# A change to a kernel

A Trainium2 kernel in Tile. Each change is traced through the code before it is run; then its result is given, and at the end why.

## The inputs

From the reference program:

~~~python
D_MODEL = 2048
BATCH = 1
SEQ = 256
DEPTH = 2
GRID_W = 64
CTX_LEN = 256
MIX = D_MODEL
N_MIXERS = 4
BR = MIX // N_MIXERS
S5_GSIZE = 16
S5_GROUPS = BR // S5_GSIZE
S5_STATE = 64
HY_ORDER = 2
HY_EMB = 33
HY_BANDS = (HY_EMB - 1) // 2
HY_FFN = 64
HY_SHORT = 3
HY_FAST_DECAY = 0.3
HY_SLOW_DECAY = 1.5
HY_TARGET = 1e-2
RET_HEADS = 4
RET_DK = BR // RET_HEADS
RET_DV = BR // RET_HEADS
RET_CHUNK = 128
GLA_HEADS = 4
GLA_KW = BR // 2
GLA_DK = GLA_KW // GLA_HEADS
GLA_DV = BR // GLA_HEADS
GLA_LR = 16
GLA_TAU = 16.0
GLA_CHUNK = 64
ROPE_BASE = 10000.0
EPS = 1e-6
SEGMENTS = (
    ('s5_u', BR), ('s5_g', BR),
    ('hy_x', 3 * BR), ('hy_g', BR),
    ('ret_q', RET_HEADS * RET_DK), ('ret_k', RET_HEADS * RET_DK), ('ret_v', BR), ('ret_g', BR),
    ('gla_q', GLA_KW), ('gla_k', GLA_KW), ('gla_v', BR), ('gla_lr', 2 * GLA_LR), ('gla_g', BR),
)
SEG_NAMES = tuple(name for name, _ in SEGMENTS)
IN_W = sum(size for _, size in SEGMENTS)
F32 = jnp.float32
~~~

The reference program's inputs, by name, type and shape:

~~~text
x: float32 [1, 256, 2048]
c: float32 [1, 2048]
ctx: float32 [1, 256, 2048]
c_ctx: float32 [2048]
norm_w: float32 [2, 2048]
ada_w: float32 [2, 2048, 6144]
ada_b: float32 [2, 6144]
w_in: float32 [2, 2048, 6688]
w_out: float32 [2, 2048, 2048]
s5_a_re: float32 [2, 2, 32, 64]
s5_a_im: float32 [2, 2, 32, 64]
s5_log_dt: float32 [2, 2, 32]
s5_b_re: float32 [2, 2, 32, 64, 16]
s5_b_im: float32 [2, 2, 32, 64, 16]
s5_c_re: float32 [2, 2, 32, 16, 64]
s5_c_im: float32 [2, 2, 32, 16, 64]
s5_d: float32 [2, 512]
s5_glu_w: float32 [2, 512, 512]
s5_glu_b: float32 [2, 512]
hy_conv_w: float32 [2, 3, 1536]
hy_conv_b: float32 [2, 1536]
hy_w1: float32 [2, 33, 64]
hy_b1: float32 [2, 64]
hy_f1: float32 [2, 64]
hy_w2: float32 [2, 64, 64]
hy_b2: float32 [2, 64]
hy_f2: float32 [2, 64]
hy_w3: float32 [2, 64, 64]
hy_b3: float32 [2, 64]
hy_f3: float32 [2, 64]
hy_w4: float32 [2, 64, 2048]
hy_bias: float32 [2, 2, 512]
ret_norm_w: float32 [2, 512]
gla_gate_w: float32 [2, 2, 16, 256]
gla_gate_b: float32 [2, 2, 256]
gla_norm_w: float32 [2, 512]
final_norm_w: float32 [2048]
~~~

## The kernel

This version passes the check below. Parts that the changes do not touch are left out, as marked.

~~~python
import math
from contextlib import ExitStack
import numpy as np
import concourse.bass as bass
import concourse.tile as tile
from concourse import mybir
from concourse._compat import with_exitstack
F32 = mybir.dt.float32
F32R = mybir.dt.float32r
I32 = mybir.dt.int32
AF = mybir.ActivationFunctionType
OP = mybir.AluOpType
PSUM = bass.MemoryType.PSUM
DRAM = bass.MemoryType.DRAM
D = 2048
KT = D // 128
IN_W = 6688
LC = 256
T = 512
OFF = {'s5_u': 0, 's5_g': 512, 'hy_x': 1024, 'hy_g': 2560, 'ret_q': 3072, 'ret_k': 3584, 'ret_v': 4096,
       'ret_g': 4608, 'gla_q': 5120, 'gla_k': 5376, 'gla_v': 5632, 'gla_lr': 6144, 'gla_g': 6176}
EPS = 1e-6
MAGIC = 12582912.0
# ... lines 24 to 28 left out
PI = float(np.nextafter(np.float32(math.pi), np.float32(0)))
def constants():
    f8 = np.float64
    c = {}
    c['ident'] = np.eye(128)
    c['ones'] = np.ones((128, 128))
    m = np.arange(256, dtype=f8)
    w = 2 * np.pi * (m + 0.5) / 512
# ... lines 37 to 59 left out
    for h in range(4):
        g = 1.0 - 2.0 ** (-5.0 - h)
        d = s[None, :] - s[:, None]
        ll = g ** np.abs(d) + (d == 0)
        cl = g ** (256 + d) + g ** (256 - d)
        rm[h, 0] = ll.reshape(2, 128, 256).transpose(1, 0, 2)
        rm[h, 1] = cl.reshape(2, 128, 256).transpose(1, 0, 2)
    c['rmask'] = rm * 128 ** -0.5
    inv = 10000.0 ** (-np.arange(32, dtype=f8) / 32)
    pos = np.arange(256)
    al = np.concatenate([(pos // 64)[:, None] * inv, (pos % 64)[:, None] * inv], axis=-1)
    ac = pos[:, None] * (10000.0 ** (-np.arange(64, dtype=f8) / 64))
    ang = np.concatenate([ac, al], 0).T
    c['rope'] = np.stack([np.concatenate([np.cos(ang)] * 2, 0), np.concatenate([-np.sin(ang), np.sin(ang)], 0)], 1)
    sm = np.ones((128, 512))
    sm[:, ::64] = 0
    c['smask'] = sm
    s64 = np.arange(64)
    gm = np.stack([s64[:, None] <= s64[None, :], s64[:, None] >= s64[None, :]], 1)
    c['qidx'] = np.broadcast_to(np.arange(64, dtype=f8), (128, 64))
    md = np.zeros((128, 16))
    for q in range(4):
        md[q * 32:q * 32 + 16] = np.eye(16)
    c['mdiag'] = md
    c = {k: np.ascontiguousarray(v, dtype=np.float32) for k, v in c.items()}
    c['gmask'] = np.ascontiguousarray(np.concatenate([gm, gm], 0).astype(np.int32))
    return c
STAGES = (0, 1, 2, 4, 6, 8)
GRP, GRP0 = 4, 2
MARK = lambda label: None
LAST = ['']
def mark(label):
    LAST[0] = label
    MARK(label)
class Net:
    def __init__(self, ctx, tc, I, C):
        self.tc, self.nc, self.I, self.C = tc, tc.nc, I, C
        nc = tc.nc
        self.kp = ctx.enter_context(tc.tile_pool(name="kp", bufs=1))
        self.sm = ctx.enter_context(tc.tile_pool(name="sm", bufs=2))
        self.tp = ctx.enter_context(tc.tile_pool(name="tp", bufs=2))
        self.ps = ctx.enter_context(tc.tile_pool(name="ps", bufs=4, space=PSUM))
        self.dr = ctx.enter_context(tc.tile_pool(name="dr", bufs=2, space=DRAM))
        self.wp = ctx.enter_context(tc.tile_pool(name="wp", bufs=4))
        self.hp = ctx.enter_context(tc.tile_pool(name="hp", bufs=32))
        kp = self.kp
        self.K = {}
        for k in ('ident', 'ones', 'qidx', 'mdiag', 'gmask'):
            a = C[k]
            t = kp.tile(list(a.shape), I32 if k == 'gmask' else F32, name="c_" + k)
            nc.scalar.dma_start(t, a)
            self.K[k] = t
        self.eps = kp.tile([128, 1], F32, name="eps")
        nc.vector.memset(self.eps, EPS)
        self.hpi = kp.tile([128, 1], F32, name="hpi")
        nc.vector.memset(self.hpi, math.pi / 2)
        self.bg = iter(())
        self.cur = 'A'
    def t2(self):
        return self.tp.tile([128, 512], F32, name="m" + self.cur, tag="m" + self.cur, bufs=NM[self.cur])
    def trt(self):
        return self.tp.tile([128, 512], F32, name="tr", tag="tr", bufs=NTR)
    def hs(self, dt=F32R):
        return self.hp.tile([128, 512], dt, name="hs", tag="hs", bufs=32)
    def const2(self, ap):
        t = self.t2()
        n = 1
        for d in ap.shape[1:]:
            n *= d
        v = t[:ap.shape[0], :n]
        if len(ap.shape) > 2:
            ap = ap.rearrange("p a b -> p (a b)")
        self.nc.scalar.dma_start(v, ap)
        return v
    def pm(self):
        return self.ps.tile([128, 512], F32, name="p" + self.cur, tag="p" + self.cur, bufs=2)
    def pj(self):
        return self.ps.tile([128, 512], F32, name="pj", tag="pj", bufs=3)
    def cp(self, out, in_, eng='s'):
        if eng == 's':
            self.nc.scalar.copy(out, in_)
        elif eng == 'v':
            self.nc.vector.tensor_copy(out, in_)
        else:
            self.nc.gpsimd.tensor_copy(out, in_)
    def tt(self, out, a, b, op, eng='v'):
        (self.nc.vector if eng == 'v' else self.nc.gpsimd).tensor_tensor(out, a, b, op=op)
    def mul(self, out, a, b, eng='v'):
        self.tt(out, a, b, OP.mult, eng)
    def add(self, out, a, b, eng='v'):
        self.tt(out, a, b, OP.add, eng)
    def sub(self, out, a, b, eng='v'):
        self.tt(out, a, b, OP.subtract, eng)
    def stt(self, out, in0, scalar, in1, op0=OP.mult, op1=OP.add):
        self.nc.vector.scalar_tensor_tensor(out, in0, scalar, in1, op0=op0, op1=op1)
    def mm(self, out, lhsT, rhs, start=True, stop=True):
        self.nc.tensor.matmul(out, lhsT, rhs, start=start, stop=stop)
    def tr(self, out, in_):
        p = in_.shape[0]
        self.nc.tensor.transpose(out, in_, self.K['ident'][:p, :p])
    def reduce_2pi(self, r, x, n):
        nc = self.nc
        nc.vector.tensor_scalar(n, x, 1.0 / (2 * math.pi), MAGIC, op0=OP.mult, op1=OP.add)
        nc.vector.tensor_scalar(n, n, MAGIC, None, op0=OP.subtract)
        self.stt(r, n, -C1, x)
        self.stt(r, n, -C2, r)
        self.stt(r, n, -C3, r)
        nc.vector.tensor_scalar(r, r, PI, -PI, op0=OP.min, op1=OP.max)
    def exp_acc(self, out, x, n, r, ni):
        nc = self.nc
        nc.vector.tensor_scalar(out, x, -104.0, 89.0, op0=OP.max, op1=OP.min)
        x = out
        nc.vector.tensor_scalar(n, x, 1.0 / math.log(2.0), MAGIC, op0=OP.mult, op1=OP.add)
        nc.vector.tensor_scalar(n, n, MAGIC, -127.0, op0=OP.subtract, op1=OP.max)
        nc.vector.tensor_scalar(n, n, 128.0, None, op0=OP.min)
        self.stt(r, n, -L1, x)
        self.stt(r, n, -L2, r)
        nc.vector.tensor_scalar(out, r, 1.0 / 5040, None, op0=OP.mult)
        for k in (720, 120, 24, 6, 2, 1):
            self.stt(out, out, 1.0 / k, r, op0=OP.add, op1=OP.mult)
        nc.vector.tensor_scalar(n, n, 127.0, None, op0=OP.add)
        self.cp(ni, n, 'v')
        nc.vector.tensor_scalar(ni, ni, 23, None, op0=OP.logical_shift_left)
        self.stt(out, out, 1.0, ni.bitcast(F32), op0=OP.add, op1=OP.mult)
    def rsqrt_mean(self, r, ss, n, c0=0, g=1):
        r, ss = (x.rearrange("p (g c) -> p g c", g=g)[:, :, c0:] for x in (r, ss))
        self.nc.scalar.activation(r, ss, AF.Sqrt, bias=self.eps[:r.shape[0]], scale=1.0 / n)
        self.nc.vector.reciprocal(r, r)
    VEC = {'norm_w': (0, 16), 'glu_b': (16, 4), 'conv_w': (20, 36), 'conv_b': (56, 12), 'hy_bias': (68, 8),
           'ret_norm': (76, 4), 'gla_norm': (80, 4), 'gate_b': (84, 4)}
    def vectors(self, i):
        nc, I = self.nc, self.I
        rows = self.t2()[:, :128]
        src = {'norm_w': I['norm_w'][i], 'glu_b': I['s5_glu_b'][i], 'conv_w': I['hy_conv_w'][i].rearrange("a b -> (a b)"),
               'conv_b': I['hy_conv_b'][i], 'hy_bias': I['hy_bias'][i].rearrange("a b -> (a b)"),
               'ret_norm': I['ret_norm_w'][i], 'gla_norm': I['gla_norm_w'][i],
               'gate_b': I['gla_gate_b'][i].rearrange("a b -> (a b)")}
        for k, (o, n) in self.VEC.items():
            nc.scalar.dma_start(rows[o:o + n], src[k].rearrange("(n p) -> n p", p=128))
        p = self.pm()
        self.tr(p[:, :88], rows[:88])
        v = self.sm.tile([128, 88], F32, name="vec")
        self.cp(v, p[:, :88])
        return v
    def gla(self, i, v, qd, kd_, vd, lrs, lat_only, y_cb):
        mark(f'gla{i}')
        nc, K = self.nc, self.K
        pl = self.pm()
# ... lines 208 to 222 left out
        for ct in range(2):
# ... lines 224 to 227 left out
            for a in range(2):
                nc.sync.dma_start(vt[a].rearrange("p (t c) -> p t c", t=2),
                                  vd[a * 256:(a + 1) * 256, ct * 256:(ct + 1) * 256].rearrange("(t p) c -> p t c", p=128))
            vv = lambda t, h2: vt[t // 2][:, (t % 2) * 256 + h2 * 128:(t % 2) * 256 + (h2 + 1) * 128]
            QS, KS, QI, SLOT = {}, {}, {}, {}
            for d in range(2):
# ... lines 234 to 243 left out
                if d == 0:
                    nc.vector.tensor_tensor_scan(b, smask, m, initial=0.0, op0=OP.mult, op1=OP.add)
                else:
                    nc.vector.tensor_tensor_scan(b[:, ::-1], smask, m[:, ::-1], initial=0.0, op0=OP.mult, op1=OP.add)
                bv = b.rearrange("p (c t) -> p c t", t=64)
                ref, last = (31, 63) if d == 0 else (32, 0)
# ... lines 250 to 259 left out
                dec = self.sm.tile([128, 8], F32, name="dec")
# ... lines 261 to 271 left out
                S = [self.t2(), self.t2()]
# ... lines 273 to 291 left out
            ss = self.sm.tile([128, 8], F32, name="gss")
            o = {}
            for t in tts:
# ... lines 295 to 301 left out
                for h2 in range(2):
                    for d in range(2):
                        for c2 in range(2):
                            cs = slice(c2 * 64, (c2 + 1) * 64)
                            nc.vector.copy_predicated(bd[cs, d, h2, cs], K['gmask'][cs, d, :], pav[h2][cs, d, :])
                at = self.t2()
                atv = at[:, :256].rearrange("p (h t) -> p h t", h=2)
# ... lines 309 to 311 left out
                for h2 in range(2):
                    po = self.pm()
                    hs = slice(h2 * 64, (h2 + 1) * 64)
                    hc = slice(0, 128)
                    todo = [(c2, 2 * t + c2, d) for c2 in range(2) for d in range(2) if 2 * t + c2 in SLOT[d]]
                    self.mm(po[:, hc], atv[:, h2, :], vv(t, h2), start=True, stop=not todo)
                    for n, (c2, c, d) in enumerate(todo):
                        self.mm(po[c2 * 64:(c2 + 1) * 64, hc], QI[d][hs, c * 64:(c + 1) * 64], SLOT[d][c][hs],
                                start=False, stop=n == len(todo) - 1 or todo[n + 1][0] != c2)
                    o[t, h2] = oo[:, (t % 2) * 256 + h2 * 128:(t % 2) * 256 + (h2 + 1) * 128]
                    self.norm_part(po[:, hc], o[t, h2], ss[:, h2 * 4 + t:h2 * 4 + t + 1])
# ... lines 323 to 325 left out
    def norm_part(self, po, o, ss):
        j = self.sm.tile([128, 128], F32, name="junk")
        self.nc.scalar.activation(j, po, AF.Square, accum_out=ss)
        self.cp(o, po)
    def norm_out(self, o, r, lo, h, y_cb):
        p = self.pm()
        for n, x in enumerate(o):
            self.nc.vector.tensor_scalar(x, x, r[:, n:n + 1], None, op0=OP.mult)
            self.tr(p[:, lo + n * 128:lo + (n + 1) * 128], x)
        y_cb(h, p)
    def ret(self, qd, kd, vd, lat_only, y_cb):
        mark(f'ret{int(lat_only)}')
        nc = self.nc
        cosT, sinT = self.t2(), self.t2()
# ... lines 340 to 343 left out
        for h in range(4):
            qk = []
            for xd, lo in ((qd, lat), (kd, 0)):
# ... lines 347 to 352 left out
                self.add(x[:, lo:], x[:, lo:], sw[:, lo:])
                qk.append(x)
            q, k = qk
            vt = self.t2()
# ... lines 357 to 369 left out
            ss = self.sm.tile([128, 4], F32, name="rss")
            po = self.pm()
            for t in tts:
                src = [('cc', 0), ('cc', 1)] if t < 2 else [('cl', 0), ('cl', 1), ('ll', 0), ('ll', 1)]
                for n, (key, s) in enumerate(src):
                    s4 = s + (2 if key == 'll' else 0)
                    self.mm(po[:, t * 128:(t + 1) * 128], att[key][:, s * 256 + (t % 2) * 128:s * 256 + (t % 2 + 1) * 128],
# ... lines 377 to 389 left out
    def hy_filters(self, i):
        nc, I, K = self.nc, self.I, self.K
        mark(f'hyf{i}')
        sv = self.sm.tile([128, 6], F32, name="hyv", bufs=1)
# ... lines 394 to 418 left out
        nc, I, K = self.nc, self.I, self.K
# ... lines 420 to 471 left out
    def hy_conv(self, v, ct, p, lat_only):
        nc = self.nc
        wo, bo = self.VEC['conv_w'][0], self.VEC['conv_b'][0]
        w = [v[:, wo + j * 12 + ct:wo + j * 12 + ct + 1] for j in range(3)]
        x = self.trt()
        n = 256 if lat_only else 512
        nc.scalar.activation(x[:, :n], p[:, :n], AF.Identity, bias=v[:, bo + ct:bo + ct + 1], scale=w[1])
        xs, pv = (a[:, :n].rearrange("p (s t) -> p s t", t=256) for a in (x, p))
        self.stt(xs[:, :, 1:], pv[:, :, :-1], w[0], xs[:, :, 1:])
        self.stt(xs[:, :, :-1], pv[:, :, 1:], w[2], xs[:, :, :-1])
        return x
    def hyena(self, i, v, kfd, xd, lat_only, y_cb):
# ... lines 484 to 494 left out
        for o in range(2):
            for s in range(ns):
# ... lines 497 to 510 left out
                Y = {}
# ... lines 512 to 553 left out
    def cmul(self, orr, oi, ar, ai, br, bi, t1, t2, eng=('v', 'v')):
        e0, e1 = eng
        self.mul(orr, ar, br, e0)
        self.mul(t1, ai, bi, e0)
        self.sub(orr, orr, t1, e0)
        self.mul(oi, ar, bi, e1)
        self.mul(t2, ai, br, e1)
        self.add(oi, oi, t2, e1)
    def s5_params(self, i):
        mark(f's5par{i}')
        nc, I, K = self.nc, self.I, self.K
        P = {}
# ... lines 566 to 569 left out
        ld = self.sm.tile([32, 2], F32, name="s5ld", bufs=1)
# ... lines 571 to 576 left out
        sa, sb, sc = (self.t2().rearrange("p (k g) -> p k g", g=32) for _ in range(3))
        a_re, a_im, dt, lam, mag, th, r, n, sn, cs, den, t1, co_re, co_im, nr, t8 = (sa[:, k] for k in range(16))
        prm = self.sm.tile([128, 2, 32], F32, name="s5prm", bufs=1)
# ... lines 580 to 593 left out
        nc.scalar.activation(cs, t1, AF.Sin, scale=-1.0, bias=self.hpi)
        nc.vector.tensor_scalar(t1, r, 8.0, None, op0=OP.mult)
        self.reduce_2pi(ph, t1, n)
        pr, pi = sb[:, 0:9], sc[:, 0:9]
        nc.vector.memset(pr[:, 0], 1.0)
        nc.vector.memset(pi[:, 0], 0.0)
        self.mul(pr[:, 1], mag, cs)
        self.mul(pi[:, 1], mag, sn)
        for m in (1, 2, 4):
            b = lambda x: x[:, m:m + 1].to_broadcast([128, m, 32])
            ta, tc = sb[:, 9:9 + m], sc[:, 9:9 + m]
            self.cmul(pr[:, m + 1:2 * m + 1], pi[:, m + 1:2 * m + 1], pr[:, 1:m + 1], pi[:, 1:m + 1], b(pr), b(pi), ta, tc)
        nc.vector.tensor_scalar(nr, pr[:, 1], 1.0, None, op0=OP.subtract)
# ... lines 607 to 618 left out
        py, px = (self.t2().rearrange("p (r g t) -> p r g t", r=2, t=8) for _ in range(2))
        lo, hi = slice(0, 64), slice(64, 128)
        for ri, w in ((0, pr), (1, pi)):
            up = lambda h, s: w[h, s].rearrange("p t g -> p g t")
            self.cp(py[lo, ri], up(lo, slice(0, 8)), 'v')
            self.cp(py[hi, ri], up(hi, slice(7, None, -1)), 'v')
# ... lines 625 to 632 left out
        cbr = self.sm.tile([128, 33, 16], F32, name="cbr", bufs=1)
        cbi = self.sm.tile([128, 33, 16], F32, name="cbi", bufs=1)
        nc.vector.memset(cbr[:, 32], 0.0)
        nc.vector.memset(cbi[:, 32], 0.0)
        bc = lambda x: x[:, :, None].to_broadcast([128, 32, 16])
        g3 = lambda x: x.rearrange("p (g i) -> p g i", i=16)
        t3, t4 = self.t2(), self.t2()
        self.cmul(cbr[:, :32], cbi[:, :32], g3(braw[0]), g3(braw[1]), bc(co_re), bc(co_im), g3(t3), g3(t4))
        P['cb'] = (cbr, cbi)
        dq = self.sm.tile([128, 8], F32, name="s5d", bufs=1)
# ... lines 643 to 649 left out
        for k in ('s5_c_re', 's5_c_im'):
# ... lines 651 to 659 left out
            self.cp(y, p)
            P['c'].append(y.rearrange("p (g o) -> p g o", o=16))
        return P
    def s5_gen(self, i, P, hb):
        mark(f's5gen{i}')
        nc, K = self.nc, self.K
        g0 = hb * 4
        gs = slice(g0, g0 + 4)
        v4 = lambda x: x.rearrange("p (g o t) -> p g o t", g=4, o=16)
        bo = lambda x: x[:, gs, :, None].to_broadcast([128, 4, 16, 8])
        bt = lambda x: x[:, gs, None, :].to_broadcast([128, 4, 16, 8])
        ta, tb = self.t2(), self.t2()
        wr, wi, xr, xi = (self.t2() for _ in range(4))
# ... lines 673 to 702 left out
        self.add(kcv[:, 7], kcv[:, 7], pv[0][:, 0])
        self.stt(kcv[:, 7], K['mdiag'], P['dq'][:, hb:hb + 1], kcv[:, 7])
        kd = self.dr.tile([128, 240], F32, name="kd")
        nc.sync.dma_start(kd, kc[:, :240])
        M = self.t2()
        for q in range(4):
            src = bass.AP(tensor=kd.tensor, offset=kd.offset + q * 32 * 240, ap=[[240, 16], [16, 8], [1, 128]])
            nc.sync.dma_start(M[:, q * 128:(q + 1) * 128], src)
        Ws = []
        for x in (xr, xi):
# ... lines 713 to 716 left out
            self.cp(w, p)
            Ws.append(w)
        t1, snp, rho = (self.t2() for _ in range(3))
        ang, cs = t1[:, :256], t1[:, 256:]
        sn = snp[:, :256]
        v = lambda x: x.rearrange("p (g q) -> p g q", q=64)
        self.mul(v(ang), K['qidx'][:, None, :].to_broadcast([128, 4, 64]), P['ph'][:, gs, None].to_broadcast([128, 4, 64]), 'g')
        self.reduce_2pi(ang, ang, snp[:, 256:])
        nc.scalar.activation(sn, ang, AF.Sin)
        nc.scalar.activation(ang, ang, AF.Abs)
        nc.scalar.activation(cs, ang, AF.Sin, scale=-1.0, bias=self.hpi)
        nc.gpsimd.tensor_scalar(snp[:, 256:], sn, -1.0, 0.0, op0=OP.mult, op1=OP.add)
        rv = rho.rearrange("p (r g q) -> p r g q", r=2, q=64)
        for r in range(2):
# ... lines 731 to 733 left out
    def s5_run(self, u, G, lat_only, y):
        mark(f's5run{int(lat_only)}')
        nc = self.nc
        p = self.pm()
        for q in range(4):
            uq = u[:, q * 64:(q + 1) * 64]
            ur = uq.rearrange("p (s c) -> p s c", s=2)[:, :, ::-1]
            for ri in range(2):
# ... lines 742 to 744 left out
                self.mm(o[64:].rearrange("p (s c) -> p s c", s=2), w[:, 64:], ur)
        r2 = lambda x: x.rearrange("p (r f) -> p r f", r=2)
        csb = G['cs'][:, None, :].to_broadcast([128, 2, 256])
        snb = r2(G['snp'])
# ... lines 749 to 753 left out
        c = self.t2()
        nc.vector.tensor_tensor_scan(c, G['rho'], a, initial=0.0, op0=OP.mult, op1=OP.add)
        self.mul(r2(a), r2(c), csb)
        self.mul(r2(b), r2(c)[:, ::-1], snb, 'g')
# ... lines 758 to 766 left out
        py = self.pm()
# ... lines 768 to 783 left out
    def s5_store_u(self, ud):
        def f(ct, p):
            x = self.trt()
            self.cp(x.rearrange("p (t q) -> p t q", t=8)[:, ::-1], p.rearrange("p (q t) -> p t q", t=8))
            self.nc.sync.dma_start(ud[ct * 8:(ct + 1) * 8].rearrange("g (i t) q -> (g i) (t q)", t=8), x)
        return f
    def s5_mix(self, i, P, v, ud, lat_only, y_cb):
        nc, I = self.nc, self.I
        nq = 32 if lat_only else 64
        yd = self.dr.tile([32, 128, nq], F32, name=f"yd{i}", bufs=1)
        for b in range(4):
            U = self.t2()
            nc.sync.dma_start(U.rearrange("p (g q) -> p g q", g=8), ud[b * 8:(b + 1) * 8].rearrange("g p q -> p g q"))
            y = self.t2()
            for h in range(2):
                G = self.s5_gen(i, P, 2 * b + h)
                self.s5_run(U[:, h * 256:(h + 1) * 256], G, lat_only, y[:, h * 4 * nq:(h + 1) * 4 * nq])
            nc.sync.dma_start(yd[b * 8:(b + 1) * 8].rearrange("g p q -> p g q"), y[:, :8 * nq].rearrange("p (g q) -> p g q", g=8))
        mark(f's5glu{i}')
        g = []
        n = 8 * nq
        gb = self.VEC['glu_b'][0]
        for ct in range(4):
            y = self.t2()
            nc.sync.dma_start(y[:, :n], yd[ct * 8:(ct + 1) * 8].rearrange("g (o t) q -> (g o) (t q)", t=8))
            nc.scalar.activation(y[:, :n], y[:, :n], AF.Gelu_apprx_tanh)
            g.append(y)
        w = []
        for k in range(4):
            x = self.t2()
            nc.sync.dma_start(x, I['s5_glu_w'][i, k * 128:(k + 1) * 128])
            w.append(x)
        for ct in range(4):
            p = self.pm()
# ... lines 818 to 821 left out
            o = self.t2()
            tq = lambda x: x[:, :n].rearrange("p (t q) -> p t q", t=8)
            self.mul(o[:, :n].rearrange("p (q t) -> p t q", t=8), tq(g[ct]), tq(s))
            y_cb(ct, o)
    def s5_test(self, i, v, u_src, lat_only, wo):
        ud = self.dr.tile([32, 128, 64], F32, name="ud")
        for ct in range(4):
            x = u_src(ct)
            p = self.pm()
            self.nc.vector.tensor_copy(p, x)
            self.s5_store_u(ud)(ct, p)
        def cb(ct, o):
            p = self.pm()
            lo = 256 if lat_only else 0
            self.cp(p[:, lo:], o[:, :512 - lo])
            wo(ct, p)
        P = self.s5_params(i)
        self.s5_mix(i, P, v, ud, lat_only, cb)
    def split(self, hi, lo, x):
        self.nc.scalar.copy(hi, x)
        self.nc.vector.tensor_tensor(lo, x, hi.bitcast(F32), op=OP.subtract)
    def raw(self):
        return self.wp.tile([128, 2, 272], F32, name="raw", tag="raw", bufs=NRAW)
    def whl(self, tag):
        return self.wp.tile([128, 2, 272], F32R, name=tag, tag=tag, bufs=NHL)
    def wpart(self, src, r0, c0, w, step=True):
        raw = self.raw()[:, :, :w]
        self.nc.sync.dma_start(raw, src[r0:r0 + 256, c0:c0 + w].rearrange("(k p) c -> p k c", p=128))
        hi, lo = self.whl('whi')[:, :, :w], self.whl('wlo')[:, :, :w]
        self.split(hi, lo, raw)
        if step:
            self.step()
        return hi, lo
    def step(self, n=1):
        lab = LAST[0]
        for _ in range(n):
            next(self.bg, None)
        mark(lab)
    def proj_part(self, W, kq, c0, ps, t0, first, last, step=True):
        hi, lo = self.wpart(W, kq * 256, c0, 256, step)
        for j in range(2):
            cs = slice(j * 128, (j + 1) * 128)
            o = ps[j][:, t0:]
            for k in range(2):
                xh, xl = self.hh[kq * 2 + k][:, t0:], self.hl[kq * 2 + k][:, t0:]
                self.mm(o, hi[:, k, cs], xh, start=first and k == 0, stop=False)
                self.mm(o, hi[:, k, cs], xl, start=False, stop=False)
                self.mm(o, lo[:, k, cs], xh, start=False, stop=last and k == 1)
    def proj_t(self, W, c0, ncol, t0, cb):
        mark(f'pt{int(t0 > 0)}@{c0}')
        for a in range(0, ncol, 256):
            ps = [self.pj(), self.pj()]
            for kq in range(8):
                self.proj_part(W, kq, c0 + a, ps, t0, kq == 0, kq == 7)
            for j in range(2):
                cb(a // 128 + j, ps[j])
    def proj_n(self, W, c0, w, toks, cb, banks=None, order=range(8), step=True):
        mark(f'pn{len(toks)}@{c0}')
        per = 512 // w
        banks = [b() for b in banks or [self.pj] * (-(-len(toks) // per))]
        for nq, kq in enumerate(order):
            hi, lo = self.wpart(W, kq * 256, c0, w, step)
            for n, t in enumerate(toks):
                tk = slice(t * 128, (t + 1) * 128)
                o = banks[n // per][:, n % per * w:(n % per + 1) * w]
                for k in range(2):
                    kk = kq * 2 + k
                    mm = lambda a, b, start, stop: self.nc.tensor.matmul(o, a, b, start=start, stop=stop, skip_group_check=per > 1)
                    mm(self.hh[kk][:, tk], hi[:, k], nq == 0 and k == 0 and n % per == 0, False)
                    mm(self.hh[kk][:, tk], lo[:, k], False, False)
                    mm(self.hl[kk][:, tk], hi[:, k], False, nq == 7 and k == 1)
        for n, t in enumerate(toks):
            cb(t, banks[n // per][:, n % per * w:(n % per + 1) * w])
    def silu_c(self):
        nc = self.nc
        sc = self.kp.tile([128, KT, 32], F32, name="sc")
        nc.vector.memset(sc, 0.0)
        c2 = self.kp.tile([128, 2, KT], F32, name="c2")
        nc.sync.dma_start(c2[:, 0], self.I['c'].rearrange("b (p k) -> p (b k)", k=KT))
        nc.sync.dma_start(c2[:, 1], self.I['c_ctx'].rearrange("(p k) -> p k", k=KT))
        nc.scalar.activation(sc[:, :, 0:2], c2.rearrange("p v k -> p k v"), AF.Silu)
        self.sc = sc
    def ada(self, i, cols, n, group, done):
        nc = self.nc
        w = n // 2
        p = self.ps.tile([128, 512], F32, name="pa", tag="pa", bufs=1)[:, :w]
        src = self.I['ada_w'][i].rearrange("(p k) c -> p k c", k=KT)
        wl = min(n, 512)
        nk = 512 // wl
        loads = [(k, s, a) for k in range(0, KT, nk) for s in range(2) for a in range(0, n, wl)]
        todo = []
        for m, (k, s, a) in enumerate(loads):
            mark(f'ada{i}')
            x = self.raw().rearrange("p a b -> p (a b)")[:, :512].rearrange("p (k c) -> p k c", k=nk)
            nc.sync.dma_start(x, src[:, k:k + nk, cols[s] + a:cols[s] + a + wl])
            for dk in range(nk):
                for b in range(0, wl, w):
                    todo.append((2 * s + (a + b) // w, k + dk, x[:, dk, b:b + w]))
            if (m + 1) % group == 0:
                for j, kk, xx in todo:
                    self.mm(p[j * 32:(j + 1) * 32], self.sc[:, kk], xx, start=kk == 0, stop=kk == KT - 1)
                todo = []
            if m < len(loads) - 1:
                yield
        r = self.sm.tile([128, 512], F32, name="adr", bufs=1)[:, :w]
        self.cp(r, p)
        done(r)
        yield
    def ada_cols(self, r, adab, k0, m):
        n = r.shape[1] // 128
        p = self.ps.tile([128, 512], F32, name="pa", tag="pa", bufs=1)
        for s in range(n):
            self.tr(p[:, s * 128:(s + 1) * 128], r[:, s * 128:(s + 1) * 128])
        pv = p[:, :n * 128].rearrange("p (s j w) -> p j s w", s=n, w=32)
        for sec in range(2):
            b = adab[:, sec * 16 + k0:sec * 16 + k0 + 2 * n].rearrange("p (j s) -> p j s", s=n)[:, :, :, None].to_broadcast([128, 2, n, 2])
            mv = m[:, sec, k0:k0 + 2 * n].rearrange("p (j s) v -> p j s v", s=n)
            self.add(mv, pv[:, 2 * sec:2 * sec + 2, :, 0:2], b)
    def ada_feat(self, i, f0, n, m, adab, group=GRP):
        return self.ada(i, (f0, 2048 + f0), n, group, lambda r: self.ada_cols(r, adab, f0 // 128, m))
    def ada_gate(self, i):
        def done(r):
            self.nc.sync.dma_start(self.gd[i], r)
        return self.ada(i, (4096, 5120), 1024, GRP, done)
    def gate_row(self, i, v, j):
        nc = self.nc
        x, b = self.t2(), self.t2()
        nc.sync.dma_start(x, self.gd[i][j * 32 + v].partition_broadcast(128))
        nc.sync.dma_start(b, self.I['ada_b'][i, 4096 + j * 512:4096 + (j + 1) * 512].partition_broadcast(128))
        self.add(x, x, b, 'g')
        return x
    def adab_cols(self, i):
        rows = self.t2()[:48, :128]
        self.nc.scalar.dma_start(rows, self.I['ada_b'][i].rearrange("(n p) -> n p", p=128))
        p = self.pm()
        self.tr(p[:, :48], rows)
        b = self.sm.tile([128, 48], F32, name="adab")
        self.cp(b, p[:, :48], 'v')
        return b
    def sumsq(self, ss, n, x):
        j = self.trt()[:, :x.shape[1]]
        self.nc.scalar.activation(j, x, AF.Square, accum_out=ss[:, n:n + 1])
    def rstd(self, ss):
        nt = ss.shape[1]
        s = self.sm.tile([128, 4], F32, name="xs1")[:, :nt]
        self.nc.vector.reduce_sum(s, ss, axis=mybir.AxisListType.X)
        r = self.sm.tile([128, 4], F32, name="xrs")[:, :nt]
        self.rsqrt_mean(r, s, D)
        return r
    def rrow(self, rs):
        p = self.pm()
        for t in range(4):
            d = self.sm.tile([128, 128], F32, name="junk")
            self.nc.vector.tensor_scalar(d, self.K['ident'], rs[:, t:t + 1], None, op0=OP.mult)
            self.mm(p[:, t * 128:(t + 1) * 128], self.K['ones'], d)
        x = self.t2()
        self.cp(x, p)
        return x
    def warm_sqrt(self, ss):
        j = self.sm.tile([128, 1], F32, name="warm")
        self.nc.scalar.activation(j, ss[:, 0, 0:1], AF.Sqrt, bias=self.eps, scale=1.0 / D)
    def make_h(self, k, x, m, vec, rrow):
        mark('makeh')
        nc = self.nc
        a = self.sm.tile([128, 2], F32, name="acol", bufs=4)
        self.stt(a, m[:, 1, k], 1.0, vec[:, k:k + 1].to_broadcast([128, 2]), op0=OP.add, op1=OP.mult)
        f = self.trt()
        halves = ((1, slice(0, 256)), (0, slice(256, 512)))
        for v, ts in halves:
            self.stt(f[:, ts], x[:, ts], a[:, v:v + 1], rrow[:, ts], op0=OP.mult, op1=OP.mult)
        hi, lo = self.hs(), self.hs()
        for v, ts in halves:
            b = m[:, 0, k, v:v + 1]
            nc.scalar.activation(hi[:, ts], f[:, ts], AF.Identity, bias=b)
            self.stt(lo[:, ts], f[:, ts], b, hi[:, ts].bitcast(F32), op0=OP.add, op1=OP.subtract)
        self.hh.append(hi)
        self.hl.append(lo)
    def y_put(self, lat):
        lo = 256 if lat else 0
        self.ys = self.dr.tile([16, 128, 512], F32, name="ys")
        def put(k, x):
            self.nc.sync.dma_start(self.ys[k, :, :512 - lo], x[:, :512 - lo])
        def y_from_psum(base):
            def f(h, p):
                x = self.t2()
                self.cp(x[:, lo:], p[:, lo:])
                put(base + h, x[:, lo:])
            return f
        return put, y_from_psum
    def spill(self, dst, t0, scale=None):
        def f(j, p):
            x = self.trt()
            if scale:
                self.nc.scalar.mul(x[:, t0:], p[:, t0:], scale)
            else:
                self.cp(x[:, t0:], p[:, t0:])
            self.nc.sync.dma_start(dst[j * 128:(j + 1) * 128, t0:], x[:, t0:])
        return f
    def spill_n(self, dst, c0, w):
        def f(t, p):
            x = self.trt()
            self.cp(x[:, :w], p[:, :w])
            self.nc.sync.dma_start(dst[t * 128:(t + 1) * 128, c0:c0 + w], x[:, :w])
        return f
    def dram(self, name, a, b):
        return self.dr.tile([a, b], F32, name=name)
    def qk_units(self, lat):
        lo = 256 if lat else 0
        self.ud, self.gq, self.gk = self.dr.tile([32, 128, 64], F32, name="ud"), self.dram("gq", 256, 512), self.dram("gk", 256, 512)
        self.rq, self.rk = self.dram("rq", 512, 512), self.dram("rk", 512, 512)
        return [('s5_u', 512, 0, self.s5_store_u(self.ud)), ('gla_q', 256, lo, self.spill(self.gq, lo, 0.125)),
                ('gla_k', 256, 0, self.spill(self.gk, 0)), ('ret_q', 512, lo, self.spill(self.rq, lo)),
                ('ret_k', 512, 0, self.spill(self.rk, 0))]
    def layer0_qk(self, xT, m, adab, vec, rrow, between):
        W = self.I['w_in'][0]
        units = [(OFF[n] + a, a // 128, cb) for n, w, _, cb in self.qk_units(False) for a in range(0, w, 256)]
        part = {}
        bounds = STAGES
        stage = lambda f: self.ada_feat(0, bounds[f] * 256, (bounds[f + 1] - bounds[f]) * 256, m, adab, 1 if f == 0 else GRP0)
        for _ in stage(0):
            pass
        last = len(bounds) - 2
        for f in range(last + 1):
            kqs = range(bounds[f], bounds[f + 1])
# ... lines 1046 to 1048 left out
            if f < last:
                self.bg = stage(f + 1)
                steps = (bounds[f + 2] - bounds[f + 1]) * 16 // (len(units) * len(kqs))
            between(f)
            for n, (c0, j0, cb) in enumerate(units):
                bank = self.pj if n % 2 == 0 else self.pm
                self.cur = 'B'
                ps = [bank(), bank()]
                mark(f'qk{f}')
                for kq in kqs:
                    self.proj_part(W, kq, c0, ps, 0, kq == kqs[0], kq == kqs[-1], False)
                    self.step(steps)
                for j in range(2):
                    if f == 0:
                        part[n, j] = self.t2()
                        self.cp(part[n, j], ps[j])
                    else:
                        self.add(part[n, j], part[n, j], ps[j])
                    if f == last:
                        cb(j0 + j, part[n, j])
            for _ in self.bg:
                pass
    def layer(self, i, vec, P, kfd, before_gates):
        nc, I = self.nc, self.I
        lat = i == 1
        W = I['w_in'][i]
# ... lines 1075 to 1078 left out
        if lat:
            units = self.qk_units(lat)
            proj = lambda k: self.proj_t(W, OFF[units[k][0]], *units[k][1:])
            proj(0)
        self.cur = 'A'
# ... lines 1084 to 1089 left out
        def ev(t, p):
            x = self.trt()
            self.cp(x[:, :240], p[:, :240])
            nc.sync.dma_start(vd[t * 128:(t + 1) * 128, 272:], x[:, :240])
            x = self.sm.tile([128, 32], F32, name="lrn", bufs=4)
            self.cp(x, p[:, 240:272], 'v')
            lrs[t] = x
# ... lines 1097 to 1110 left out
        def hx(j, p):
            x = self.hy_conv(vec, j, p[:, lo:], lat)
            nc.sync.dma_start(xd[j * 128:(j + 1) * 128, :n], x[:, :n])
        self.proj_t(W, OFF['hy_x'], 1536, lo, hx)
        self.cur = 'B'
        self.hyena(i, vec, kfd, xd, lat, lambda ct, o: put(4 + ct, o))
        self.cur = 'A'
        before_gates()
        y = {}
        def gate(base, nv):
            def f(j, p):
                s = self.trt()
                nc.scalar.activation(s[:, :n], p[:, lo:], AF.Silu)
                o = y[base + j] = self.t2()
                o = o[:, :n]
                nc.sync.dma_start(o, self.ys[base + j, :, :n])
                if nv is None:
                    self.mul(o, o, s[:, :n])
                else:
                    c = self.VEC[nv][0] + j
                    self.stt(o, o, vec[:, c:c + 1], s[:, :n], op1=OP.mult)
            return f
        self.proj_t(W, OFF['s5_g'], 512, lo, gate(0, None))
        self.proj_t(W, OFF['gla_g'], 512, lo, gate(12, 'gla_norm'))
        self.proj_t(W, OFF['ret_g'], 512, lo, gate(8, 'ret_norm'))
        self.proj_t(W, OFF['hy_g'], 512, lo, gate(4, None))
        mark(f'ysplit{i}')
        self.hh, self.hl = [None] * 16, [None] * 16
        for k in (0, 1, 2, 3, 12, 13, 14, 15, 8, 9, 10, 11, 4, 5, 6, 7):
            hi, l_ = self.hs(), self.hs()
            self.split(hi[:, :n], l_[:, :n], y[k][:, :n])
            self.hh[k], self.hl[k] = hi, l_
    WKQ = (0, 1, 6, 7, 4, 5, 2, 3)
    def w_out(self, i, c, toks, t0, x, gt, ss, step=True):
        cs = slice(c % 2 * 256, (c % 2 + 1) * 256)
        mark(f'wout{i}')
        def res(t, p):
            xx = x(t, c // 2)[:, cs]
            j = self.trt()[:, :256]
            self.mul(j, p[:, :256], gt[1 if t + t0 < 2 else 0][:, cs])
            self.add(xx, xx, j, 'v' if c == 7 else 'g')
            self.sumsq(ss[:, t], c, xx)
        self.proj_n(self.I['w_out'][i], c * 256, 256, toks, res, order=self.WKQ, step=step)
    def run(self, out):
        nc, I, tc = self.nc, self.I, self.tc
        self.gd = [self.dr.tile([128, 512], F32, name=f"gd{i}", bufs=1) for i in range(2)]
        kfd = [self.dr.tile([2, 2, 2, 128, 512], F32, name=f"kfd{i}", bufs=1) for i in range(2)]
        x1d = self.dr.tile([256, 2048], F32, name="x1d", bufs=1)
        src = lambda t: I['ctx'][0, t * 128:(t + 1) * 128] if t < 2 else I['x'][0, (t - 2) * 128:(t - 1) * 128]
        self.silu_c()
        self.cur = 'B'
        rows = []
        for t in range(4):
            r = [self.t2() for _ in range(4)]
            for c in range(4):
                nc.sync.dma_start(r[c], src(t)[:, c * 512:(c + 1) * 512])
            rows.append(r)
        self.cur = 'A'
        vec = [self.vectors(0), self.vectors(1)]
        adab = [self.adab_cols(0), self.adab_cols(1)]
        m = [self.sm.tile([128, 2, 16, 2], F32, name=f"mod{i}", bufs=1) for i in range(2)]
        hk = self.hy_kf(0, kfd[0])
        ss = self.sm.tile([128, 4, 8], F32, name="xss")
        for t in range(4):
            for c in range(4):
                self.sumsq(ss[:, t], c, rows[t][c])
        rrow = self.rrow(self.rstd(ss[:, :, :4]))
        self.cur = 'B'
        xT = []
        for k in range(KT):
            p = self.pm()
            for t in range(4):
                self.tr(p[:, t * 128:(t + 1) * 128], rows[t][k // 4][:, (k % 4) * 128:(k % 4 + 1) * 128])
            x = self.hs(F32)
            self.cp(x, p, 's' if k % 2 else 'v')
            xT.append(x)
        self.hh, self.hl = [], []
        Ps = {}
        def between(f):
            self.cur = 'A'
            if f == 1:
                for _ in hk:
                    pass
            if f == 1:
                Ps[0] = self.s5_params(0)
        self.layer0_qk(xT, m[0], adab[0], vec[0], rrow, between)
        def background():
            yield from self.ada_gate(0)
            for q in range(4):
                yield from self.ada_feat(1, q * 512, 512, m[1], adab[1])
            yield from self.ada_gate(1)
        self.bg = background()
        nxt = {}
        self.layer(0, vec[0], Ps[0], kfd[0], lambda: nxt.update({v: self.gate_row(0, v, 0) for v in (1, 0)}))
        x1, xT = {}, []
        def x0(t, c):
            if (t, c) not in x1:
                cur, self.cur = self.cur, 'B'
                x1[t, c] = self.t2()
                self.cur = cur
                nc.sync.dma_start(x1[t, c], src(t)[:, c * 512:(c + 1) * 512])
            return x1[t, c]
        ss = self.sm.tile([128, 4, 8], F32, name="xss")
        for c in range(8):
            self.cur = 'A'
            if c % 2 == 0:
                gt, nxt = nxt, {v: self.gate_row(0, v, c // 2 + 1) for v in (1, 0)} if c < 6 else None
            if c == 6:
                self.warm_sqrt(ss)
            self.w_out(0, c, range(4), 0, x0, gt, ss, c < 6)
            if c % 2:
                for t in (2, 3):
                    nc.sync.dma_start(x1d[(t - 2) * 128:(t - 1) * 128, c // 2 * 512:(c // 2 + 1) * 512], x1[t, c // 2])
            self.cur = 'B'
            for k in (2 * c, 2 * c + 1):
# ... lines 1226 to 1229 left out
                self.cp(x, p, 's' if k % 2 else 'v')
                xT.append(x)
            self.cur = 'A'
            if c == 0:
# ... lines 1234 to 1239 left out
        self.hh, self.hl = [], []
        for k in range(KT):
            self.make_h(k, xT[k], m[1], vec[1], rrow)
        nxt = {}
        self.layer(1, vec[1], Ps[1], kfd[1], lambda: nxt.update({0: self.gate_row(1, 0, 0)}))
        x2 = {}
        def xl(t, c):
            if (t, c) not in x2:
                cur, self.cur = self.cur, 'B'
                x2[t, c] = self.t2()
                self.cur = cur
                nc.sync.dma_start(x2[t, c], x1d[t * 128:(t + 1) * 128, c * 512:(c + 1) * 512])
            return x2[t, c]
        ss = self.sm.tile([128, 2, 8], F32, name="xs2")
        for c in range(8):
            if c == 6:
                self.warm_sqrt(ss)
            if c % 2 == 0:
                gt, nxt = nxt, {0: self.gate_row(1, 0, c // 2 + 1)} if c < 6 else None
                fw = self.t2()
                nc.scalar.dma_start(fw, I['final_norm_w'][c // 2 * 512:(c // 2 + 1) * 512].partition_broadcast(128))
            self.w_out(1, c, range(2), 2, xl, gt, ss)
            cs = slice(c % 2 * 256, (c % 2 + 1) * 256)
            for t in range(2):
                xx = x2[t, c // 2][:, cs]
                self.mul(xx, xx, fw[:, cs], 'v' if c == 7 else 'g')
        mark('final')
        rs = self.rstd(ss)
        for t in range(2):
            for c in range(4):
                x, r = x2[t, c], rs[:, t:t + 1]
                if c == 2:
                    nc.scalar.mul(x, x, r)
                else:
                    nc.vector.tensor_scalar(x, x, r, None, op0=OP.mult)
                (nc.sync if c % 2 else nc.scalar).dma_start(out[0, t * 128:(t + 1) * 128, c * 512:(c + 1) * 512], x)
@with_exitstack
def tile_kernel(ctx: ExitStack, tc: tile.TileContext, I, C, out):
    N = Net(ctx, tc, I, C)
    N.run(out)
NM = {'A': 16, 'B': 20}
NTR, NRAW, NHL = 5, 9, 6
def kernel(**inputs):
    import concourse.bacc as _bacc
    from concourse.bass_utils import run_bass_kernel_spmd as _run
    nc = _bacc.Bacc("TRN2", target_bir_lowering=False, num_devices=1)
    arrays, I, C = {}, {}, {}
    for pre, src, dst in (("in_", inputs, I), ("const_", constants(), C)):
        for name, a in src.items():
            a = np.ascontiguousarray(a)
            arrays[f"{pre}{name}_dram"] = a
            dst[name] = nc.dram_tensor(f"{pre}{name}_dram", a.shape, mybir.dt.from_np(a.dtype), kind="ExternalInput").ap()
    out = nc.dram_tensor("out_0_dram", (1, 256, D), F32, kind="ExternalOutput").ap()
    with tile.TileContext(nc, schedule_with_timeline_sim=True) as tc:
        tile_kernel(tc, I, C, out)
    r = _run(nc, [arrays], core_ids=[0])
    return r.results[0]["out_0_dram"]
~~~

## The check

Each version is built for the chip and then run in the instruction-level simulator with its race detector on. The run must end, and the outputs must be finite and agree with the reference within bounds. A version can fail by a data race, a semaphore race, a deadlock, NaN or inf, wrong values, a read of memory that it has not written, or a refusal by the build. The simulator fills memory that was never written with NaN and refuses most reads of bytes that still belong to an earlier tile. Tile gives a tile its slot at its first write; tiles of one tag take their slots in the order in which the code first writes them, while other ready work may be reordered; a deadlock over slots is found when the kernel is built. The race detector takes semaphore waits and drains, with what follows from them, as order. Queue order serves between TensorE's matmuls and transposes, except in the row-tile case below; on another engine it does not order a compute instruction's write after an earlier compute instruction's read, whatever the distance. It also counts as data races, when nothing orders them, two engines on one PSUM bank and 32-partition quadrant, reads included; two matmuls from different row tiles of one tiling mode into one bank and quadrant; and two Pool instructions in which different Q7 cores both read or both write the same 16 partitions, the cores being counted from each operand's start partition. A wait on an engine's compute instruction covers its earlier compute instructions. Most reads of SBUF or PSUM bytes last written under another tensor's name are refused, padding included.

## Change 1, to the kernel above

~~~diff
--- before.py
+++ after.py
@@ -81,6 +81,7 @@
     for q in range(4):
         md[q * 32:q * 32 + 16] = np.eye(16)
     c['mdiag'] = md
+    c['ones1'] = np.broadcast_to(np.eye(2, 32), (128, 2, 32))
     c = {k: np.ascontiguousarray(v, dtype=np.float32) for k, v in c.items()}
     c['gmask'] = np.ascontiguousarray(np.concatenate([gm, gm], 0).astype(np.int32))
     return c
@@ -101,10 +102,11 @@
         self.ps = ctx.enter_context(tc.tile_pool(name="ps", bufs=4, space=PSUM))
         self.dr = ctx.enter_context(tc.tile_pool(name="dr", bufs=2, space=DRAM))
         self.wp = ctx.enter_context(tc.tile_pool(name="wp", bufs=4))
+        self.acp = ctx.enter_context(tc.tile_pool(name="acp", bufs=4))
         self.hp = ctx.enter_context(tc.tile_pool(name="hp", bufs=32))
         kp = self.kp
         self.K = {}
-        for k in ('ident', 'ones', 'qidx', 'mdiag', 'gmask'):
+        for k in ('ident', 'ones', 'qidx', 'mdiag', 'gmask', 'ones1'):
             a = C[k]
             t = kp.tile(list(a.shape), I32 if k == 'gmask' else F32, name="c_" + k)
             nc.scalar.dma_start(t, a)
@@ -114,6 +116,7 @@
         self.hpi = kp.tile([128, 1], F32, name="hpi")
         nc.vector.memset(self.hpi, math.pi / 2)
         self.bg = iter(())
+        self.due, self.rate = 0.0, RATE
         self.cur = 'A'
     def t2(self):
         return self.tp.tile([128, 512], F32, name="m" + self.cur, tag="m" + self.cur, bufs=NM[self.cur])
@@ -850,7 +853,10 @@
         hi, lo = self.whl('whi')[:, :, :w], self.whl('wlo')[:, :, :w]
         self.split(hi, lo, raw)
         if step:
-            self.step()
+            self.due += self.rate
+            n = int(self.due)
+            self.due -= n
+            self.step(n)
         return hi, lo
     def step(self, n=1):
         lab = LAST[0]
@@ -939,14 +945,57 @@
             self.add(mv, pv[:, 2 * sec:2 * sec + 2, :, 0:2], b)
     def ada_feat(self, i, f0, n, m, adab, group=GRP):
         return self.ada(i, (f0, 2048 + f0), n, group, lambda r: self.ada_cols(r, adab, f0 // 128, m))
+    def ada_el(self, i, cols, nv, done):
+        nc = self.nc
+        src = self.I['ada_w'][i].rearrange("(p k) c -> p k c", k=KT)
+        acc = {(s, v): self.acp.tile([128, 512], F32, name="acc", tag="acc", bufs=4) for s in range(2) for v in range(nv)}
+        todo = []
+        def take():
+            s, k, x = todo.pop(0)
+            mark(f'ada{i}')
+            for v in range(nv):
+                e = ELENG[v]
+                a, c = acc[s, v], self.sc[:, k, v:v + 1]
+                if k == 0:
+                    e(nc).tensor_scalar(a, x, c, 0.0, op0=OP.mult, op1=OP.add)
+                else:
+                    e(nc).scalar_tensor_tensor(a, x, c, a, op0=OP.mult, op1=OP.add)
+        for s in range(2):
+            for k in range(KT):
+                mark(f'ada{i}')
+                x = self.raw().rearrange("p a b -> p (a b)")[:, :512]
+                nc.sync.dma_start(x, src[:, k, cols[s]:cols[s] + 512])
+                todo.append((s, k, x))
+                if len(todo) > ELAG:
+                    take()
+                yield
+        while todo:
+            take()
+        p = self.ps.tile([128, 512], F32, name="pa", tag="pa", bufs=1)[:, :256]
+        for v in range(nv):
+            for s in range(2):
+                for a in range(2):
+                    j = 2 * s + a
+                    self.mm(p[j * 32:(j + 1) * 32], self.K['ones1'][:, v], acc[s, v][:, a * 256:(a + 1) * 256],
+                            start=v == 0, stop=v == nv - 1)
+        r = self.sm.tile([128, 512], F32, name="adr", bufs=1)[:, :256]
+        self.cp(r, p)
+        done(r)
+        yield
+    def ada_feat_el(self, i, f0, m, adab):
+        return self.ada_el(i, (f0, 2048 + f0), 2, lambda r: self.ada_cols(r, adab, f0 // 128, m))
     def ada_gate(self, i):
-        def done(r):
-            self.nc.sync.dma_start(self.gd[i], r)
-        return self.ada(i, (4096, 5120), 1024, GRP, done)
+        def done(a):
+            def f(r):
+                self.nc.sync.dma_start(self.gd[i][:, a], r)
+            return f
+        for a in range(2):
+            yield from self.ada_el(i, (4096 + a * 1024, 4608 + a * 1024), 2 - i, done(a))
     def gate_row(self, i, v, j):
         nc = self.nc
         x, b = self.t2(), self.t2()
-        nc.sync.dma_start(x, self.gd[i][j * 32 + v].partition_broadcast(128))
+        for b_ in range(2):
+            nc.sync.dma_start(x[:, b_ * 256:(b_ + 1) * 256], self.gd[i][(2 * (j % 2) + b_) * 32 + v, j // 2].partition_broadcast(128))
         nc.sync.dma_start(b, self.I['ada_b'][i, 4096 + j * 512:4096 + (j + 1) * 512].partition_broadcast(128))
         self.add(x, x, b, 'g')
         return x
@@ -1153,7 +1202,7 @@
         self.proj_n(self.I['w_out'][i], c * 256, 256, toks, res, order=self.WKQ, step=step)
     def run(self, out):
         nc, I, tc = self.nc, self.I, self.tc
-        self.gd = [self.dr.tile([128, 512], F32, name=f"gd{i}", bufs=1) for i in range(2)]
+        self.gd = [self.dr.tile([128, 2, 256], F32, name=f"gd{i}", bufs=1) for i in range(2)]
         kfd = [self.dr.tile([2, 2, 2, 128, 512], F32, name=f"kfd{i}", bufs=1) for i in range(2)]
         x1d = self.dr.tile([256, 2048], F32, name="x1d", bufs=1)
         src = lambda t: I['ctx'][0, t * 128:(t + 1) * 128] if t < 2 else I['x'][0, (t - 2) * 128:(t - 1) * 128]
@@ -1197,7 +1246,7 @@
         def background():
             yield from self.ada_gate(0)
             for q in range(4):
-                yield from self.ada_feat(1, q * 512, 512, m[1], adab[1])
+                yield from self.ada_feat_el(1, q * 512, m[1], adab[1])
             yield from self.ada_gate(1)
         self.bg = background()
         nxt = {}
@@ -1278,7 +1327,10 @@
     N = Net(ctx, tc, I, C)
     N.run(out)
 NM = {'A': 16, 'B': 20}
-NTR, NRAW, NHL = 5, 9, 6
+NTR, NRAW, NHL = 5, 7, 5
+ELENG = (lambda nc: nc.vector, lambda nc: nc.vector)
+ELAG = 2
+RATE = 1.2
 def kernel(**inputs):
     import concourse.bacc as _bacc
     from concourse.bass_utils import run_bass_kernel_spmd as _run
~~~

### Trace

**Step 1. The diff, hunk by hunk.**
- `constants()`: new `c['ones1']`, `np.eye(2, 32)` broadcast to (128, 2, 32), float32.
- `Net.__init__`: new SBUF pool `acp`; `ones1` is loaded into `kp` as `c_ones1`; new host numbers `self.due` and `self.rate`.
- `wpart`: one `self.step()` becomes `self.step(n)`, with n drawn from a 1.2 accumulator.
- New `ada_el` and `ada_feat_el`: tags `acc` (4), `raw`, `pa` (1), `adr` (1); VectorE accumulation, then matmuls against `ones1`.
- `ada_gate`: two passes of `ada_el`, writing `self.gd[i][:, a]`.
- `gate_row`: two broadcast DMAs of 256 columns in place of one of 512.
- `run`: `gd` is [128, 2, 256] in DRAM; the layer-1 features use `ada_feat_el`.
- Constants: `NRAW` 9 to 7, `NHL` 6 to 5; `ELENG` vector twice, `ELAG` 2, `RATE` 1.2.

**Step 2. Does it fit?** Growth per partition: `acc` 4 × 2048 = 8192 bytes and `c_ones1` 2 × 32 × 4 = 256 bytes, 8448 in all. A `raw`, `whi` or `wlo` tile is 2 × 272 × 4 = 2176 bytes. Two fewer `raw` and one fewer of each of `whi` and `wlo` give back 4 × 2176 = 8704. The net is −256 bytes, so SBUF does not grow. PSUM tags are unchanged. Space closes.

**Step 3. What does the reduction compute?** `ones1[:, v]` is [128, 32], one in column v and zero elsewhere. With rhs `acc[s, v][:, a*256:(a+1)*256]`, the product is 32 rows by 256 columns: row v holds the sum over partitions, the others zero. The accumulator holds, per partition p, the sum over k of `x[p, k, col] * sc[p, k, v]`. That is the old product summed over k first. Rows of `p` are `j*32 + v` with j = 2s + a, as in `ada` with n = 512. For nv = 1 (gate of layer 1), row 1 is zero; its only readers are `gate_row(1, 0, ...)`, with v = 0. The values match.

**Step 4. PSUM bits.** Trips run v = 0: j = 0, 1, 2, 3 with `start=True`; v = 1: j = 0..3 with `start=False`. Could a later start clear an earlier group? The Trainium skill's PSUM page makes the zero region bank × written quadrants. Each j writes exactly one 32-partition quadrant, and the four groups are independent. Each spans K = 128, so no distinct row tiles arise. All 128 rows of the 256 columns are written before `self.cp(r, p)`, so no unwritten PSUM is read.

**Step 5. Operands on VectorE.** `tensor_scalar(a, x, c, 0.0, ...)` has a [128, 1] fp32 pointer scalar and an immediate. `scalar_tensor_tensor(a, x, c, a, ...)` has two fp32 SBUF inputs starting at partition 0, hence one quadrant, and writes in place at the same addresses. `a` is first written at k = 0, where it is not read. `sc` is written in `silu_c`, called first in `run`. Each k reads the previous k's result; those are tracked tile accesses, so semaphores cover the same-engine read after write.

**Step 6. The `acc` slots.** Tiles are declared in order (0,0), (0,1), (1,0), (1,1), and first written in that order: s = 0 at its k = 0 take, s = 1 at its own. The next call's first write follows the previous call's matmuls in the code, so a release is always reachable. For `pa`, the generator's bank is copied to `r` before `ada_cols` writes its own. For `adr`, one slot is read by `done` before the next call writes it. No cycle.

**Step 7. Can the raw ring starve?** After each append, `take()` runs once three are queued, so two raws remain held across a yield. Seven slots leave five for `wpart`, each released by its `split`. Slots come from a free pool, so two long-held tiles do not block the other five. In `layer0_qk` the groups are 1 and 2, holding at most one across a `wpart`. `w_out` with `step=False` at c = 6 and 7 adds 16 wparts with two raws held; the five cycle through them. `whi` and `wlo` have five slots each, with consumers directly behind. Closed.

**Step 8. Is everything produced before it is read?** Each `ada_el` takes 32 load yields plus one that drains and calls `done`: 33 `next` calls. `ada_gate(0)` needs 66, the four features 132 (198 cumulative), `ada_gate(1)` 66 (264).
- Before `before_gates` in layer 0: `hy_x` gives 6 × 8 = 48 wparts. The gla_v/lr and ret_v projections are partly left out; two 8-wpart calls each would make 80. 80 × 1.2 = 96 ≥ 66. Even 48 × 1.2 = 57 plus the 16 plain steps that the passing 64-step version needed beyond 48 gives 73.
- Before `make_h` reads `m[1]`: gates add 64, `w_out` c = 0..5 adds 48, total 192. The old need, 64 + 128 = 192, agrees exactly. Now about 230 ≥ 198.
- Generator state there: 32 steps into `ada_gate(1)`, two raws held, which is step 7's case. Rounding in the sum of 1.2 shifts this by one at most.
- Layer 1 before its gates: 64 wparts of q/k units and 48 of `hy_x` give 134 steps, against about 34 needed. `gd[1]` is complete.

**Step 9. The gate layout.** `ada_el` for a covers columns 4096 + 1024a and 4608 + 1024a, 512 each; row block 2s + a' holds 256 of them. Chunk j starts at 4096 + 512j: a = j // 2, s = j % 2, a' = `b_`. `gate_row` reads `[(2 * (j % 2) + b_) * 32 + v, j // 2]`. For j = 3, b_ = 1: row block 3, a = 1, column 5120 + 512 + 256 = 5888 = 4096 + 1536 + 256. Correct. Both halves of x are filled before `self.add`. The `gd` bytes are written under that name before those reads, and the DRAM dependency is tracked on the tile.

**Step 10. Feature columns.** cols = (f0, 2048 + f0), r is [128, 256], so `ada_cols` gets n = 2 and `k0 = f0 // 128`, as before for n = 512. `self.raw()` flattened is 544 columns, cut to 512; the DMA writes all 512 that are read.

**Step 11. Weighing.** No fault was found. The riskiest new access is `make_h`'s read of `m[1]`, which needs 198 generator steps by the end of c = 5; `self.due += self.rate` with 1.2 supplies about 230. The next is the pair of raws held through c = 6 and 7, which the five remaining slots absorb. Residual doubt lies in the left-out lines of `layer` and in the mixed pointer and immediate operand. The forecast is a pass.

Verdict before the run: it passes the check (chance of passing: 88 in 100).

### Result

The version passed the check.

## Why change 1 passed

A near version read memory that it had not written, or went out of bounds:

~~~text
RuntimeError: Attempt to read data for sbuf tensor mod1_176 (id: 41) accessed memory that's uninitialized
~~~

From that version to this one:

~~~diff
--- before.py
+++ after.py
@@ -117,4 +117,5 @@
         nc.vector.memset(self.hpi, math.pi / 2)
         self.bg = iter(())
+        self.due, self.rate = 0.0, RATE
         self.cur = 'A'
     def t2(self):
@@ -853,5 +854,8 @@
         self.split(hi, lo, raw)
         if step:
-            self.step()
+            self.due += self.rate
+            n = int(self.due)
+            self.due -= n
+            self.step(n)
         return hi, lo
     def step(self, n=1):
@@ -1327,4 +1331,5 @@
 ELENG = (lambda nc: nc.vector, lambda nc: nc.vector)
 ELAG = 2
+RATE = 1.2
 def kernel(**inputs):
     import concourse.bacc as _bacc
~~~

The change lengthens the background work. Each `ada_el` yields 2 × 16 times in its load loop and once after `done(r)`, so it takes 33 `next` calls. `ada_gate(0)` takes 66 and the four `ada_feat_el` calls 132, so the last write of `m[1]` falls on call 198. The old generators needed 64 + 4 × 32 = 192.

The supply before `make_h` reads `m[1]` is counted in stepping `wpart` calls: 48 for `hy_x`, 64 for the four gate projections, 48 for `w_out` at c = 0 to 5, and likely 32 in left-out projections, giving 192. `w_out` at c = 6 and 7 does not step. At one step per `wpart` this falls 6 short, so `ada_cols` of the last feature block has not been traced when `make_h` reads it. The near version's message names exactly that tile, `mod1_176`, as uninitialized.

`self.due += self.rate` with `RATE = 1.2` and `self.step(n)` raises the supply to about 230, above 198. The deciding rule comes from the code: a host generator emits only as many instructions as it is advanced. Tile orders a read after a write that was traced before it and cannot supply one that was not. The message confirms it.

On a chip. No chip run of this version is shown, and a pass in the simulator leaves that open.

The trace in hindsight. Step 8 decided it: it set 198 needed against about 230 supplied and noted that the old need of 192 matched the old supply exactly, which is the near version's failure. Recounted: 33 calls per `ada_el`, 192 × 1.2 = 230.4, 230 − 198 = 32 calls into `ada_gate(1)`, two `raw` tiles held there, 264 − 230 = 34 left, and 112 × 1.2 = 134 in layer 1.

Step 8 rested partly on left-out lines of `layer` for 32 of the 80 early `wpart` calls; the near version's failure is consistent with 192. The pass settles, for the checker, the doubts about the mixed pointer and immediate operand and about the held `raw` slots.

To carry over. When background work driven by `next` gains yields, count the calls up to its last needed write and compare them with the stepping calls made before the first read. A schedule that matched exactly before has no slack for even one extra yield per block.
